# A change to a kernel

A Trainium2 kernel in raw Bass. Each change is traced through the code before it is run; then its result is given, and at the end why.

## The inputs

From the reference program:

~~~python
D_MODEL = 1024
BATCH = 1
SEQ = 256
DEPTH = 1
MEM_LEN = 256
HEAD_DIM = 64
LRU_WIDTH = D_MODEL // 2
LRU_BLOCKS = 8
LRU_BLOCK_W = LRU_WIDTH // LRU_BLOCKS
CONV_W = 4
LRU_C = 8.0
MOBA_HEADS = 4
MOBA_WIDTH = MOBA_HEADS * HEAD_DIM
MOBA_BLOCK = 256
MOBA_TOPK = 3
Q_CHUNK = 128
MEM_HEADS = 4
MEM_WIDTH = MEM_HEADS * HEAD_DIM
MIX_WIDTH = LRU_WIDTH + MOBA_WIDTH + MEM_WIDTH
IN_WIDTH = 2 * LRU_WIDTH + 3 * MOBA_WIDTH + MEM_WIDTH
D_FF = ((8 * D_MODEL // 3 + 127) // 128) * 128
NORM_EPS = 1e-6
DEPTH_2 = 2
CHUNK = 64
Q_BLOCK = 128
EPS = 1e-6
MAX_OFFSET = 4096
HG_HEADS = 4
HG_DK = 128
HG_DV = 128
HG_WIDTH = HG_HEADS * HG_DV
MLA_HEADS = 8
MLA_NOPE = 64
MLA_ROPE = 32
MLA_V = 64
MLA_Q_LORA = 384
MLA_KV_LORA = 256
MLA_DQK = MLA_NOPE + MLA_ROPE
MLA_WIDTH = MLA_HEADS * MLA_V
ROPE_BASE = 10000.0
N_EXPERTS = 16
N_GROUPS = 4
EXPERTS_PER_GROUP = N_EXPERTS // N_GROUPS
TOPK_GROUPS = 1
TOP_K = 2
D_EXPERT = 512
IN_COLS = int(sum(IN_SIZES))
_drawn_inputs = setup_inputs
def setup_inputs(seed=0):
    out = dict(first_inputs(seed))
    for name, value in second_inputs(seed + 1).items():
        if name != "x":
            out[name + "_2"] = value
    return out
def setup_inputs(seed=0):
    import zlib
    import numpy as np
    out = dict(_drawn_inputs(seed))
    spreads = {}
    factors = {'ffn1_norm': 3.167,
     'mix_norm': 4.784,
     'mem_norm': 8.0,
     'lru_a_b': 27.211,
     'lru_x_b': 21.348,
     'moba_q_norm': 6.528,
     'moba_k_norm': 4.124,
     'mem_q_norm': 5.165,
     'mem_k_norm': 8.0,
     'ffn2_norm': 3.191,
     'norm1_g_2': 4.068,
     'hg_lb_logits_2': 4.631,
     'hg_norm_g_2': 29.069,
     'q_norm_g_2': 21.704,
     'kv_norm_g_2': 19.268,
     'final_g_2': 8.724,
     'lru_conv_b': 3.359,
     'norm2_g_2': 8.0,
     'router_bias_2': 8.0}
    for name, (base, spread) in spreads.items():
        noise = np.random.default_rng([zlib.crc32(name.encode()), seed]).standard_normal(out[name].shape)
        drawn = base * np.exp(spread * noise) if base else spread * noise
        out[name] = __import__('jax').numpy.asarray(drawn.astype(out[name].dtype))
    for name, factor in factors.items():
        out[name] = (out[name] * factor).astype(out[name].dtype)
    return out
~~~

## The kernel

This version passes the check below. Parts that the changes do not touch are left out, as marked.

~~~python
from contextlib import ExitStack
import numpy as np
import concourse.bass as bass
from concourse import mybir
F32 = mybir.dt.float32
F32R = mybir.dt.float32r
I32 = mybir.dt.int32
U8 = mybir.dt.uint8
ALU = mybir.AluOpType
ACT = mybir.ActivationFunctionType
AX = mybir.AxisListType
P = 128
SEQ = 256
T = SEQ // P
D = 1024
KC = D // P
# ... lines 17 to 23 left out
HGH, DK = 4, 128
# ... lines 25 to 27 left out
NE, NG, EPG, DE = 16, 4, 4, 512
CHUNK = 64
FB = 256
RING = 6
TILE = 2048
LEVELS = [1, 2, 4, 8, 16, 32, 64, 128]
NEG = -1.0e30
MISC = QL + KVL + ROPE
MISC_AT = (0, FB, MISC - FB)
ADA = 6 * D
ADA_LOOP, ADA_EDGE = 1280, 512
ADA_OPS = 6 * KC
ARENA = 27200
PICKS = T * SEQ + P
# ... lines 42 to 52 stand in the diff
    if kind == "down":
        return 3 * n - 1 if c == n - 1 else 3 * c + 4
    off = {"gate": 0, "up": 1}[kind]
    return off if c == 0 else 3 * c - 1 + off
def build(nc, a):
    ctx = ExitStack()
    with ctx:
        def sb(name, shape, dt=F32):
            return ctx.enter_context(nc.sbuf_tensor("sb_" + name, shape, dt))
        def sem(name):
            return ctx.enter_context(nc.semaphore(name))
        bank = [ctx.enter_context(nc.psum_tensor(f"bank{i}", [P, 512], F32)) for i in range(8)]
        x = sb("x", [P, T, D])
        hT_at = nc.sbuf_base
# ... lines 67 to 93 left out
        ranks = sb("ranks", [P, 3, NE])
        rank = ranks[:, 0, :]
# ... lines 96 to 105 left out
        def view(at, *shape):
            n = int(np.prod(shape))
            assert at + n <= ARENA, (at, shape)
            v = arena[:, at:at + n]
            if len(shape) == 2:
                v = v.rearrange("p (a b) -> p a b", b=shape[1])
            if len(shape) == 3:
                v = v.rearrange("p (a b c) -> p a b c", b=shape[1], c=shape[2])
            if len(shape) == 4:
                v = v.rearrange("p (a b c d) -> p a b c d", b=shape[1], c=shape[2], d=shape[3])
            return v
# ... lines 117 to 189 left out
        tail_hi = rounded("tail_hi", 4096, 2, TILE)
        T_BANK, P_BANK = bank[6:8], (bank[0], bank[2])
        merged = view(16960, T, D)
        diag = view(19008, KC, P)
        oa = view(8192, T, 512)
        oa_sq = view(9216, 1024)
        h_full = tuple(z[:, :, :].rearrange("p a b -> p (a b)").rearrange("p (k s) -> p k s", k=4) for z in (small_a, small_b))
        scr = small_b[:, :, :].rearrange("p a b -> p (a b)")
        hgate = xn[:, 0, :].rearrange("p (h s) -> p h s", h=HGH)
        vh = xn[:, 1, :].rearrange("p (t c) -> p t c", t=T)
        cb = view(0, NE, SEQ)
        sel = view(4096, NE, P)
        ep = view(6144, HGH * SEQ)
        combT = view(7168, SEQ)[0:NE, :]
        xg = view(0, KC, PICKS)
        xw_quarter = view(5120, KC, QUART)
        xw_half = view(5632, KC, HALF)
        xw_last = view(5632, KC, QUART)
        xw_wide = view(6144, KC, P)
        key = view(7424, NE)
        own_key = view(7440, 1)
        own_off = view(7441, 1)
        own_rank = view(7442, 1)
        above = view(7456, NE)
        turned_order = view(7472, NE)
        order_i = view(7488, 2, NE).bitcast(I32)
        comb = view(7520, T, NE)
        combT_sparse = view(7552, SEQ)[0:NE, :]
        moe_hi = rounded("moe_hi", 10240, 3, TILE)
        xw_parts = (rounded("xw_hi", 25120, KC, P), rounded("xw_lo", 26144, KC, P))
        xn_parts = (rounded("xn_hi", 14336, T, D), rounded("xn_lo", 16384, T, D))
        ye_parts = rounded("ye_parts", 16384, 2, D)
        ahead = (view(8192, TILE), view(10240, TILE), view(12288, TILE), xn[:, :, :].rearrange("p t d -> p (t d)"))
        put = rounded("put", 18432, SEQ)
        ye_half = view(16384, 512)
        ye_quarter = view(16384, SEQ)
        put_narrow = view(18432, SEQ)
# ... lines 227 to 229 left out
        rt = dist[:, :, :].rearrange("p t (a b) -> p (t a) b", b=T * NE)
        slot_no = view(24064, T * NE)
        before = view(24096, P)
        slot_row = view(24224, PICKS)
        pick_own = view(24224, T, P)
        off_f = view(24880, 2, NE)
        own = view(24912, T * NE)
        own2 = view(24944, 3, T)
        fin = level_mask[:, :, :].rearrange("p a b -> p (a b)")
        sel_r = over("sel_r", hT_at, NE, P)
        hid, hidT_hi, hidT_lo = small_a[:, 1, :], hid_hi[:, 0, :], hid_hi[:, 1, :]
        hidT_half, hidT_quarter = small_b[:, 0, 0:SEQ], small_b[:, 0, 0:P]
        def slots_of(e):
            return P if e in WIDE else QUART if e in QUARTER else HALF
        def input_of(e):
            if e == 0:
                return xg[:, :, 0:HALF]
            return xw_half if e not in QUARTER else xw_last if e == NE - 1 else xw_quarter
        acc = bank[0:4]
        IN_BANK = [bank[n] for n in (4, 5, 0, 1, 2, 3, 6, 7)]
        two = [b[:, :].rearrange("p (a c) -> p a c", a=2) for b in bank]
        rows, row_loads = {}, []
        def param(tile, name, ap, n):
            at = sum(v[2] for v in rows.values() if v[0] == tile)
            rows[name] = (tile, at, n)
            row_loads.append((tile, at, n, ap))
        def by_row(ap):
            return ap.rearrange("a (r c) -> (a r) c", c=P)
        param(0, "ffn1", by_row(a["ffn1_norm"]), 8)
        param(0, "mix", by_row(a["mix_norm"]), 8)
        param(0, "mem", by_row(a["mem_norm"]), 8)
        param(0, "ffn2", by_row(a["ffn2_norm"]), 8)
        param(0, "n1", by_row(a["norm1_g_2"]), 16)
        param(0, "n2", by_row(a["norm2_g_2"]), 16)
        param(0, "qn", by_row(a["q_norm_g_2"]), 6)
# ... lines 265 to 368 left out
        SLOT_COUNTS = dict(
            act=(("xg_act", KC // 2), ("moe_hi", 12 * len(WIDE)), ("pick_own", NE - 1),
                 ("wide_in", len(WIDE)), ("narrow_in", len(NARROW)), ("m_silu", NE), ("m_hid_hi", NE), ("ye_hi", NE), ("pos_out", NE // 2)),
            pe=(("gathered", KC), ("pos_turned", 2), ("pos_bc", NE // 2), ("w_psum", NE), ("m_hidT", NE), ("scattered", NE), ("put_round", len(QUARTER))),
            v=(("xg_dve", KC // 2), ("moe_lo", 6 * len(WIDE)), ("wide_lo", len(WIDE)), ("posT", 4), ("w_slot", NE),
               ("m_prod", NE), ("m_hid_lo", len(WIDE)), ("put", NE), ("ye_lo", len(WIDE))))
# ... lines 375 to 382 left out
        def wide_tile(kind, e):
            return 6 * WIDE.index(e) + FIRST.index(kind)
# ... lines 385 to 404 left out
        def _(sp):
# ... lines 406 to 423 left out
            for entry in stream:
# ... lines 425 to 428 left out
                if len(entry) == 4:
# ... lines 430 to 448 left out
                    def expert_at(p, i=0):
                        return sp.value_load(order_i[0:1, 0, bass.ds(TURN * i + p, 1)], min_val=0, max_val=NE - 1)
# ... lines 451 to 459 left out
                    def turn(first, before_, i=0):
                        for p in range(first, first + TURN):
# ... lines 462 to 465 left out
                    with sp.Fori(0, (NE - 4) // TURN - 1) as i:
                        turn(2 + TURN, expert_at(1 + TURN, i), i)
# ... lines 468 to 489 left out
                def step(i, c, first=False):
                    if pos or not first:
                        load(pos + ffn_pos(n, "gate", c), gate(i, c), i)
                    load(pos + ffn_pos(n, "up", c), up(i, c), i)
                    if not first:
# ... lines 495 to 501 left out
                with sp.Fori(0, turns) as i:
# ... lines 503 to 515 left out
        def _(pool):
            done = [0]
            def link(ins):
                done[0] += 1
                ins.then_inc(s["pool_chain"], 1)
                pool.wait_ge(s["pool_chain"], done[0])
# ... lines 522 to 525 left out
            pool.affine_select(out=ident[:, :], in_=ident[:, :], compare_op=ALU.not_equal, fill=1.0,
                               base=0, pattern=[[-1, P]], channel_multiplier=1).then_inc(s["ident"], 1)
            pool.dma_start(pos_i[:, :], a["positions_2"].rearrange("a (t p) -> p (a t)", p=P),
                           allow_slow_non_contiguous=True).then_inc(s["small_loads"], 16)
            for t in range(T):
                ins = pool.iota(dist[:, t, :], [[-1, SEQ]], base=t * P, channel_multiplier=1,
                                allow_small_or_imprecise_dtypes=True)
            link(ins)
            for t in range(T):
                ins = pool.affine_select(out=dist[:, t, :], in_=dist[:, t, :], compare_op=ALU.is_ge, fill=-NEG,
                                         base=t * P, pattern=[[-1, SEQ]], channel_multiplier=1)
# ... lines 537 to 542 left out
            for n in range(16):
                ins = pool.memset(rope_t[:, 0, 0, n:n + 1], float(inv[n]))
            link(pool.memset(router[:, :, NE:], 0.0))
            for h in range(2):
                pool.dma_start(router[:, 4 * h:4 * h + 4, 0:NE],
                               a["w_router_2"].rearrange("(h p k) e -> h p k e", h=2, p=P)[h]).then_inc(s["small_loads"], 16)
            pool.dma_start(rbias[:, :], a["router_bias_2"].partition_broadcast(P)).then_inc(s["small_loads"], 16)
            pool.wait_ge(s["zeroed"], 2)
            for g, name in ((0, "lru_a_w"), (1, "lru_x_w")):
                for half in range(2):
                    w = lru_w_all[half * HD:(half + 1) * HD, g, :, half * HD:(half + 1) * HD]
                    pool.dma_start(w, a[name][0].rearrange("(c h) i j -> h i c j", h=2)[half]).then_inc(s["small_loads"], 16)
            pool.wait_ge(s["silu"], 2)
            row = dict(channel_multiplier=0, allow_small_or_imprecise_dtypes=True)
            pool.iota(ranks[:, 0, :], [[-1, NE]], base=NE, **row)
            pool.iota(ranks[:, 1, :], [[1, NE]], base=0, **row)
            link(pool.memset(ranks[:, 2, 0:1], float(NE - 1)))
            for column, n in ((half_col, HALF), (quarter_col, QUART)):
# ... lines 561 to 572 stand in the diff
            upper = []
            for n, L in enumerate(LEVELS[:-1]):
                upper.append(level_mask[:, n, :].rearrange("p (m two c) -> p m two c", two=2, c=L)[:, :, 1, :])
                ins = pool.memset(upper[n], 1.0)
            link(ins)
            for n, L in enumerate(LEVELS[:-1]):
                ins = pool.affine_select(out=upper[n], in_=upper[n], compare_op=ALU.is_ge, fill=0.0,
                                         base=0, pattern=[[-2 * L, P // (2 * L)], [0, L]], channel_multiplier=1)
            link(ins)
            for n, L in enumerate(LEVELS[:-1]):
                pool.affine_select(out=upper[n], in_=upper[n], compare_op=ALU.is_ge, fill=0.0,
                                   base=L - 1, pattern=[[2 * L, P // (2 * L)], [0, L]], channel_multiplier=-1)
            link(pool.memset(level_mask[:, 7, :], 0.0))
            pool.affine_select(out=level_mask[:, 7, :], in_=level_mask[:, 7, :], compare_op=ALU.not_equal, fill=1.0,
                               base=0, pattern=[[-1, P]], channel_multiplier=1).then_inc(s["patterns"], 1)
            for l in range(LAYERS):
                pool.wait_ge(s["x"], 16 + 8 * l)
                pool.iota(slot_row, [[1, PICKS]], base=1, channel_multiplier=0, allow_small_or_imprecise_dtypes=True)
                pool.iota(slot_col[:, 0:1], [[0, 1]], base=0, channel_multiplier=1, allow_small_or_imprecise_dtypes=True)
# ... lines 592 to 595 left out
                pool.affine_select(out=before, in_=before, compare_op=ALU.is_ge, fill=0.0, base=-1,
# ... lines 597 to 603 left out
        def _(act):
# ... lines 605 to 648 left out
            def every_token(l):
# ... lines 650 to 662 left out
                with act.Fori(0, NE - 1) as i:
# ... lines 664 to 692 left out
            def ffn(name, n, base, between=None):
# ... lines 694 to 701 left out
                def silu(i, c):
                    p = c % 2
                    act.wait_ge(tiles_used, RING * i + (pos0 + ffn_pos(n, "gate", c) + 1))
                    if base + c >= 2:
                        act.wait_ge(s["hidden"], 2 * i + (base + c - 1))
                    A(small_a[:, p, :], bank[4 + 2 * p][:, :], ACT.Silu).then_inc(s["silu"], 1)
                def hidden(i, c):
                    act.wait_ge(s["product"], 2 * i + (base + c + 1))
                    A(hid_hi[:, c % 2, :], small_a[:, c % 2, :], ACT.Copy).then_inc(s["hid_hi"], 1)
                def step(i, c):
# ... lines 712 to 716 left out
                    silu(i, c)
                split(0, 1)
                silu(0, 0)
# ... lines 720 to 724 left out
                with act.Fori(0, turns) as i:
# ... lines 726 to 729 left out
            def sparse(l):
# ... lines 731 to 733 left out
                def hi(kind, e, i=0):
                    at, j = ring_at(pos0 + tile_of(kind, e)), wide_tile(kind, e)
                    act.wait_ge(ring_full[at % RING], 16 * TURN * i + 16 * (at // RING + 1))
# ... lines 737 to 747 left out
                def window(e, i=0):
                    off = act.value_load(order_i[0:1, 1, bass.ds(TURN * i + e, 1)], min_val=0, max_val=T * SEQ)
                    act.wait_ge(s["w_psum"], TURN * i + (NE * l + e))
                    if e in WIDE:
                        A(pick_own, pick[:, :, bass.ds(off, P)].bitcast(F32), ACT.Copy).then_inc(s["pick_own"], 1)
                        A(xw_parts[0][:, :, :], xg[:, :, bass.ds(off, P)], ACT.Copy)
                        A(xw_wide, xg[:, :, bass.ds(off, P)], ACT.Copy).then_inc(s["wide_in"], 1)
                    else:
                        n = slots_of(e)
                        A(pick_own.rearrange("p t (a s) -> p t a s", s=n),
                          pick[:, :, bass.ds(off, n)].bitcast(F32).unsqueeze(2).broadcast_to([P, T, P // n, n]),
                          ACT.Copy).then_inc(s["pick_own"], 1)
                        A(input_of(e), xg[:, :, bass.ds(off, n)], ACT.Copy).then_inc(s["narrow_in"], 1)
                def silu(e, i=0):
                    n = 4 * slots_of(e)
                    consumed("g1", e, i)
                    if e:
                        act.wait_ge(s["m_prod"], TURN * i + (NE * l + e))
                    A(small_a[:, 0, 0:n], bank[4][:, 0:n], ACT.Silu).then_inc(s["m_silu"], 1)
                def hid_high(e, i=0):
                    act.wait_ge(s["m_hidT"], TURN * i + (NE * l + e + 1))
                    if e in WIDE:
                        A(hidT_hi, bank[4][:, :], ACT.Copy).then_inc(s["m_hid_hi"], 1)
                    else:
                        A(hidT_quarter if e in QUARTER else hidT_half, bank[4][:, 0:4 * slots_of(e)], ACT.Copy).then_inc(s["m_hid_hi"], 1)
                def ye_high(e, i=0):
                    consumed("d1", e, i)
                    if e:
                        act.wait_ge(s["scattered"], TURN * i + (NE * l + e))
                    if e in WIDE:
                        for half in range(2):
                            ins = A(ye_parts[:, 0, half * 512:(half + 1) * 512], bank[6 + half][:, :], ACT.Copy)
                    elif e in QUARTER:
                        ins = A(ye_quarter, bank[6][:, 0:SEQ], ACT.Copy)
                    else:
                        ins = A(ye_half, bank[6][:, :], ACT.Copy)
                    ins.then_inc(s["ye_hi"], 1)
                def pos_copies(b):
                    for n in range(4):
                        act.wait_ge(s["pos_bc"], 8 * l + 4 * b + n + 1)
                        A(pos_bc[:, 8 * b + 2 * n:8 * b + 2 * n + 2, :], two[n], ACT.Copy).then_inc(s["pos_out"], 1)
                def wide(e, i=0):
                    hi("g0", e, i)
                    ye_high(e - 1, i)
                    hi("g1", e, i)
                    hi("u1", e, i)
                    window(e + 1, i)
                    silu(e, i)
                    hi("d0", e, i)
                    hid_high(e, i)
                def half_behind_wide(e, i=0):
                    hi("d1", e - 1, i)
                    ye_high(e - 1, i)
# ... lines 801 to 806 stand in the diff
                        window(e + 1, i)
                    silu(e, i)
                    if e + 1 in WIDE:
                        hi("u0", e + 1, i)
                    hid_high(e, i)
                for k in (0, 2, 4, 6):
                    expert_input(k)
                act.wait_ge(s["order"], l + 1)
                window(1)
                silu(0)
                hid_high(0)
                ye_high(0)
                pos_copies(0)
                pos_copies(1)
# ... lines 821 to 831 stand in the diff
                act.wait_ge(s[event], run)
                for r in rows_:
                    ins = A(dst[:, r, :], src(r), ACT.Exp, bias=stat[:, 4, r:r + 1], scale=scale,
                            accum_out=stat[:, 5, r:r + 1])
                return ins
            def gain(name, off=0):
                return lambda k: col(name, off + k)
            act.wait_ge(s["zeroed"], 1)
            for tile_, at, n, ap in row_loads[0::3]:
                act.dma_start(prow[at:at + n, tile_, :], ap).then_inc(s["rows_in_hw"], 16)
            for r, name in enumerate(HEAD_GAINS[0:2]):
                for half in range(2):
                    act.dma_start(prow[heads_row + r:heads_row + r + 1, 1, half * HD:(half + 1) * HD],
                                  a[name]).then_inc(s["rows_in_hw"], 16)
# ... lines 846 to 1094 left out
        def _(pe):
# ... lines 1096 to 1103 left out
            QUARTERS = ((0, 0), (0, 1), (1, 0), (1, 1))
# ... lines 1105 to 1156 left out
            def rows_parts(name, l_parts, out, start, stop, half_done=None, by_quarter=False):
                w = (ring_tile(mix_hi(name).unsqueeze(1), 0, 1024), ring_tile(w_lo, ring_at(place[name]), 1024))
                pe.wait_ge(s["mix_lo"], split_no[name] + 1)
                if by_quarter:
                    for t, half in QUARTERS:
# ... lines 1162 to 1166 left out
                        if (t, half) != QUARTERS[-1]:
                            ins.then_inc(s["acc_quarter"], 1)
# ... lines 1169 to 1191 left out
            def rows_product(pos, lhs, out, start, stop, i=0, by_quarter=False):
                landed(pos, i)
                w = slot_view(pos, 1024)
                for t, half in QUARTERS:
# ... lines 1196 to 1199 left out
                    if by_quarter and (t, half) != QUARTERS[-1]:
                        ins.then_inc(s["acc_quarter"], 1)
                ins.then_inc(tiles_used, 1)
            def every_token(l):
# ... lines 1204 to 1214 left out
                def down(e, i=0, first=False, last=False):
                    pe.wait_ge(s[f"full_dve.{l}"], 2 * i + (2 * e + 4))
                    h = small_b[:, :, :].rearrange("p a (b s) -> p (a b) s", b=2)
                    for kh, kind in enumerate(("d0", "d1")):
                        rows_product(pos0 + tile_of(kind, e), h[:, 2 * kh:2 * kh + 2, :], acc, first and kh == 0, last and kh == 1, i)
# ... lines 1220 to 1225 left out
                down(0, first=True)
                rows("u0", 1, bank[6:8], 0)
                gate_up(1)
                with pe.Fori(0, NE - 2) as i:
# ... lines 1230 to 1233 left out
                down(NE - 1, last=True)
            def ffn(name, n, base, turned):
# ... lines 1236 to 1238 left out
                def parts(i, q, kind):
                    pe.wait_ge(s["w_lo"], RING * i + (3 * base + q + 1))
                    return ring_tile(w_hi, q, kind), ring_tile(w_lo, pos0 + q, kind)
                def first(i, c, early=False):
                    p = c % 2
                    if base + c >= 2:
                        pe.wait_ge(s["hidden"], 2 * i + (base + c - 1))
# ... lines 1246 to 1258 left out
                def second(i, c, start=False, stop=False):
                    pe.wait_ge(s["hidden"], 2 * i + (base + c + 1))
                    w = parts(i, 3 * n - 1 if stop else 3 * c + 4, 1024)
                    for t, half in QUARTERS:
                        for kk in range(2):
                            for m, (hp, wp) in enumerate(PARTS):
                                h = hid_parts[hp][:, c % 2, kk * SEQ + t * P:kk * SEQ + (t + 1) * P]
                                ins = mm(acc[2 * t + half][:, :], h, w[wp][:, kk, half * 512:(half + 1) * 512],
                                         start=start and kk == 0 and m == 0, stop=stop and kk == 1 and m == 2)
                        if stop and (t, half) != QUARTERS[-1]:
                            ins.then_inc(s["acc_quarter"], 1)
                    ins.then_inc(tiles_used, 1)
                first(0, 0, early=True)
                j0, turns = loop_shape(n)
                for c in range(1, j0):
                    first(0, c)
                    second(0, c - 1, start=c == 1)
                with pe.Fori(0, turns) as i:
                    for c in (j0, j0 + 1):
                        first(i, c)
# ... lines 1279 to 1285 left out
            def sparse(l):
                pos0 = place[f"moe.{l}"]
                W6 = 6 * len(WIDE)
# ... lines 1289 to 1301 left out
                def whole(kind, e, n, i):
                    landed(pos0 + tile_of(kind, e), i, TURN)
                    return slot_view(pos0 + tile_of(kind, e), n)
                def rows(kind, e, out, kh, i=0):
                    if e not in WIDE:
# ... lines 1307 to 1319 left out
                    pe.wait_ge(s["wide_lo"], i + (len(WIDE) * l + WIDE.index(e) + 1))
# ... lines 1321 to 1326 left out
                def weights(e, i=0):
                    if e:
                        pe.wait_ge(s["pick_own"], TURN * i + ((NE - 1) * l + e))
                        if e - 1 in WIDE:
                            pe.wait_ge(s["m_hid_lo"], i + (len(WIDE) * l + WIDE.index(e - 1) + 1))
                        else:
                            pe.wait_ge(s["m_hid_hi"], TURN * i + (NE * l + e))
                    for t in range(T):
                        if e:
                            ins = mm(bank[4][:, 0:1], pick_own[:, t, :], comb[:, t, bass.ds(TURN * i + e, 1)], start=t == 0, stop=t == T - 1)
                        else:
                            for c in range(2):
                                ins = mm(bank[4][c * HALF:(c + 1) * HALF, 0:1], pick[:, t, 0:HALF].bitcast(F32),
                                         rt[:, 15, t * NE:t * NE + 1], start=t == 0, stop=t == T - 1)
                    ins.then_inc(s["w_psum"], 1)
                def down(e, i=0):
                    pe.wait_ge(s["m_hid_hi"], TURN * i + (NE * l + e + 1))
                    if e not in WIDE:
                        if e in QUARTER:
                            for kh, kind in enumerate(("d0", "d1")):
                                w = whole(kind, e, 1024, i)
                                for kk in range(2):
                                    for c in range(4):
                                        ins = mm(bank[6][c * QUART:(c + 1) * QUART, 0:SEQ],
                                                 hidT_quarter[:, (2 * kh + kk) * QUART:(2 * kh + kk + 1) * QUART],
# ... lines 1352 to 1362 left out
                        return
                    pe.wait_ge(s["m_hid_lo"], i + (len(WIDE) * l + WIDE.index(e) + 1))
                    h = [z.rearrange("p (k s) -> p k s", k=4) for z in (hidT_hi, hidT_lo)]
                    for kh, kind in enumerate(("d0", "d1")):
                        w = parts(kind, e, 1024, i)
                        for kk in range(2):
                            for m, (hp, wp) in enumerate(PARTS):
                                for half in range(2):
                                    ins = mm(bank[6 + half][:, :], h[hp][:, 2 * kh + kk, :], w[wp][:, kk, half * 512:(half + 1) * 512],
                                             start=kh == 0 and kk == 0 and m == 0, stop=kh == 1 and kk == 1 and m == 2)
                        ins.then_inc(tiles_used, 1)
                def scatter(e, i=0, first=False, last=False):
                    pe.wait_ge(s["put"], TURN * i + (NE * l + e + 1))
                    pe.wait_ge(s["ye_hi"], TURN * i + (NE * l + e + 1))
# ... lines 1377 to 1391 stand in the diff
                        return
                    for t in range(T):
                        if e in WIDE:
                            for hl in range(2):
                                for half in range(2):
                                    ins = mm(acc[2 * t + half][:, :], put[:, t * P:(t + 1) * P], ye_parts[:, hl, half * 512:(half + 1) * 512],
                                             start=first and hl == 0, stop=last and hl == 1)
                        else:
                            for c in range(2):
                                ins = mm(acc[2 * t + c][:, :], put_narrow[c * HALF:(c + 1) * HALF, t * P:(t + 1) * P],
                                         ye_half[c * HALF:(c + 1) * HALF, :], start=first, stop=last)
                    ins.then_inc(s["scattered"], 1)
                def turn_hidden(e, i=0):
                    pe.wait_ge(s["m_prod"], TURN * i + (NE * l + e + 1))
                    for j in range(slots_of(e) // QUART):
# ... lines 1407 to 1416 left out
                def gate_up(e, i=0):
                    pe.wait_ge(s["w_slot"], TURN * i + (NE * l + e + 1))
# ... lines 1419 to 1421 left out
                def expert(e, i=0):
                    rows("u0", e, bank[5], 0, i)
                    weights(e, i)
                    down(e - 1, i)
                    gate_up(e, i)
                    scatter(e - 1, i)
                    turn_hidden(e, i)
                gather()
                pe.wait_ge(s["xg_act"], (KC // 2) * l + 1)
                weights(0)
# ... lines 1432 to 1440 left out
                ins.then_inc(s["pos_turned"], 1)
                turn_hidden(0)
                pe.wait_ge(s["posT"], 4 * l + 3)
                for t in range(T):
                    ins = mm(bank[7][:, t * NE:(t + 1) * NE], combT_sparse[:, t * P:(t + 1) * P], turned_order[0:NE, :],
                             start=True, stop=True)
                ins.then_inc(s["pos_turned"], 1)
                down(0)
                spread(0)
                rows("u0", 1, bank[5], 0)
                spread(1)
                pe.wait_ge(s["posT"], 4 * (l + 1))
                weights(1)
                gate_up(1)
# ... lines 1455 to 1463 stand in the diff
                scatter(NE - 1, last=True)
                pe.wait_ge(s["scattered"], NE * (l + 1))
                pe.sem_inc(s["acc_quarter"], 1)
            def ada_sums(l, out):
                pe.wait_ge(s["ada_sum"], ADA_OPS * (l + 1))
                for n, (row, half) in enumerate((4 * q + r, half) for q in range(3) for half in range(2) for r in range(4)):
                    g = 32 * (row % 4)
                    m = 2 * row + half
                    ins = mm(out[g:g + 32, half * FB:(half + 1) * FB], row_pick[:, 12 - row:44 - row], ada_cols(m),
                             start=n < 4, stop=n >= 16, skip_group_check=True)
                ins.then_inc(s["ada_turned"], 1)
            def ada_turn(l, out):
                pe.wait_ge(s["ada_rows"], l + 1)
                pe.wait_ge(s["small_in"], 1)
# ... lines 1478 to 1500 left out
            pe.wait_ge(s["product"], n1)
# ... lines 1502 to 1597 left out
            for l in range(LAYERS):
# ... lines 1599 to 1743 left out
                for n in range(2):
                    rows_parts(f"br_a{n}.{l}", [z[:, 2 * n:2 * n + 2, :] for z in oaT_parts], acc, n == 0, n == 1,
# ... lines 1746 to 1753 left out
                for n in range(4):
                    pe.wait_ge(s["mT_dve"], 4 * l + n + 1)
                    rows_parts(f"w_out{n}.{l}", [z[:, 2 * n:2 * n + 2, :] for z in mT_parts], acc, n == 0, n == 3,
# ... lines 1757 to 1792 left out
                with pe.If(fits_ < 1):
# ... lines 1794 to 1805 left out
                    pe.sem_inc(s["acc_quarter"], 4)
# ... lines 1807 to 1812 left out
        def _(v):
            done = [0]
            def link(ins):
                done[0] += 1
                ins.then_inc(s["dve_chain"], 1)
                v.wait_ge(s["dve_chain"], done[0])
# ... lines 1819 to 1823 left out
            def inverse_root(n, width, meanwhile=None, first=0):
                sums, mean, root, inv, fix = [stat[:, q, first:first + n] for q in (0, 1, 2, 3, 6)]
# ... lines 1826 to 1880 left out
            def every_token(l):
# ... lines 1882 to 1893 left out
                with v.Fori(0, NE - 1) as i:
# ... lines 1895 to 1922 left out
            def ffn_begin(name, base):
                slot = place[name] % RING
                for half in range(2):
                    v.wait_ge(s["w_hi"], 6 * base + half + 1)
# ... lines 1927 to 1929 left out
            def ffn(name, n, base, between=(), behind=KC):
                pos0 = place[name]
                def split(i, q):
                    for half in range(2):
                        v.wait_ge(s["w_hi"], 2 * RING * i + (2 * (3 * base + q) + half + 1))
# ... lines 1935 to 1938 left out
                def product(i, c):
                    p = c % 2
                    v.wait_ge(s["silu"], 2 * i + (base + c + 1))
                    v.wait_ge(tiles_used, RING * i + (pos0 + ffn_pos(n, "up", c) + 1))
                    tt(small_a[:, p, :], small_a[:, p, :], bank[5 + 2 * p][:, :], M).then_inc(s["product"], 1)
                def hidden(i, c):
                    p = c % 2
                    v.wait_ge(s["hid_hi"], 2 * i + (base + c + 1))
# ... lines 1947 to 1965 left out
                def step(i, c, meanwhile=lambda n: None):
# ... lines 1967 to 1969 left out
                    product(i, c - 1)
# ... lines 1971 to 1984 left out
                with v.Fori(0, turns) as i:
# ... lines 1986 to 1989 left out
                product(0, n - 1)
# ... lines 1991 to 1994 left out
            def sparse(l):
                pos0 = place[f"moe.{l}"]
                def lo(kind, e, i=0):
                    slot, j = ring_at(pos0 + tile_of(kind, e)) % RING, wide_tile(kind, e)
                    for half in range(2):
                        v.wait_ge(s["moe_hi"], 12 * i + (12 * len(WIDE) * l + 2 * j + half + 1))
# ... lines 2001 to 2007 left out
                def wide_input(e, i=0):
                    v.wait_ge(s["wide_in"], i + (len(WIDE) * l + WIDE.index(e) + 1))
                    tt(xw_parts[1][:, :, :], xw_wide, xw_parts[0][:, :, :].bitcast(F32), ALU.subtract).then_inc(s["wide_lo"], 1)
                def weights(e, i=0):
                    v.wait_ge(s["w_psum"], TURN * i + (NE * l + e + 1))
                    cp(w_slot, bank[4][:, 0:1]).then_inc(s["w_slot"], 1)
                def product(e, i=0):
                    n = 4 * slots_of(e)
                    v.wait_ge(s["w_slot"], TURN * i + (NE * l + e + 1))
                    v.wait_ge(s["m_silu"], TURN * i + (NE * l + e + 1))
                    v.wait_ge(tiles_used, STEP * i + (pos0 + tile_of("u1", e) + 1))
                    stt(hid[:, 0:n], small_a[:, 0, 0:n], w_slot, bank[5][:, 0:n], M, M).then_inc(s["m_prod"], 1)
                def hid_low(e, i=0):
                    v.wait_ge(s["m_hid_hi"], TURN * i + (NE * l + e + 1))
                    tt(hidT_lo, bank[4][:, :], hidT_hi.bitcast(F32), ALU.subtract).then_inc(s["m_hid_lo"], 1)
                def puts(e, i=0):
                    if e:
                        v.wait_ge(s["scattered"], TURN * i + (NE * l + e))
                    else:
                        v.wait_ge(s["pos_out"], 8 * l + 8)
                    out, slots = (put[:, :], slot_col) if e in WIDE else (put_narrow, quarter_col if e in QUARTER else half_col)
                    ts(out, pos_bc[:, bass.ds(TURN * i + e, 1), :], slots, None, ALU.is_equal).then_inc(s["put"], 1)
                def ye_low(e, i=0):
                    v.wait_ge(s["ye_hi"], TURN * i + (NE * l + e + 1))
                    for half in range(2):
                        c = slice(half * 512, (half + 1) * 512)
                        ins = tt(ye_parts[:, 1, c], bank[6 + half][:, :], ye_parts[:, 0, c].bitcast(F32), ALU.subtract)
                    ins.then_inc(s["ye_lo"], 1)
                def wide(e, i=0):
                    weights(e, i)
                    puts(e - 1, i)
                    lo("g0", e, i)
                    lo("g1", e, i)
                    lo("u1", e, i)
                    product(e, i)
                    lo("d0", e, i)
                    hid_low(e, i)
                def half_behind_wide(e, i=0):
                    weights(e, i)
                    lo("d1", e - 1, i)
# ... lines 2048 to 2053 stand in the diff
                    if e + 1 in WIDE:
                        wide_input(e + 1, i)
                    product(e, i)
                    if e + 1 in WIDE:
                        lo("u0", e + 1, i)
                for k in (1, 3, 5, 7):
                    expert_input(k)
                weights(0)
                order_row(bank[6])
                v.wait_ge(s["routed"], 3 * l + 3)
                cp(sel_r[0:NE, :, :], turned_order[0:NE, :].unsqueeze(2).broadcast_to([NE, NE, P])).then_inc(s["posT"], 1)
                product(0)
                v.wait_ge(s["pos_turned"], 3 * l + 2)
                cp(posT[0:NE, :], bank[0][0:NE, 0:SEQ]).then_inc(s["posT"], 1)
                cp(combT_sparse, bank[0][0:NE, SEQ:2 * SEQ]).then_inc(s["posT"], 1)
                v.wait_ge(s["pos_turned"], 3 * l + 3)
                cp(comb.rearrange("p t e -> p (t e)"), bank[7][:, 0:T * NE]).then_inc(s["posT"], 1)
# ... lines 2071 to 2081 stand in the diff
            def quarter_done():
                quarters[0] += 1
                v.wait_ge(s["acc_quarter"], quarters[0])
            def add_to_x(scale, whole_done, out=acc, behind_first=lambda half: None):
                for t, half in ((0, 0), (0, 1), (1, 0), (1, 1)):
                    if t and half:
                        mean_square(0)
                        whole_done()
                    else:
                        quarter_done()
                    xs = x[:, t, half * 512:(half + 1) * 512]
                    stt(xs, out[2 * t + half][:, :], scale, xs, M, AD).then_inc(s["x"], 1)
                    if t == 0:
                        behind_first(half)
            def add_gated_to_x(whole_done):
                for t, half in ((0, 0), (0, 1), (1, 0), (1, 1)):
# ... lines 2098 to 2103 left out
                    link(tt(xn[:, t, c], acc[2 * t + half][:, :], gbc[:, c], M))
# ... lines 2105 to 2124 left out
            def rope_angles():
# ... lines 2126 to 2135 left out
                for n, quarter in ((0, 0.25), (1, 0.0)):
                    link(ts(rope_t[:, 2], rope_t[:, 1], 1 / two_pi, quarter, M, AD))
# ... lines 2138 to 2142 left out
                    link(ts(rope_t[:, 7], rope_t[:, 6], quarter * two_pi, 3.1415925, AD, ALU.min))
# ... lines 2144 to 2230 left out
            inverse_root(16, HD, lambda: taps(2), first=16)
# ... lines 2232 to 2312 left out
            for l in range(LAYERS):
# ... lines 2314 to 2391 left out
                def span(n, L):
# ... lines 2393 to 2401 left out
                    else:
# ... lines 2403 to 2405 left out
                        wide = lambda z: z.broadcast_to([P, HGH, CHUNK])
                        both = stat[:, 7, 16:16 + HGH].unsqueeze(2)
                        cp(dst[:, :, 2, :], src[:, :, 2, :])
                        tt(dst[:, :, 3, :], src[:, :, 3, :], wide(end(2)), AD)
                        tt(dst[:, :, 1, :], src[:, :, 1, :], wide(end(1)), ALU.subtract)
                        link(tt(both, end(0), end(1), AD))
                        ins = tt(dst[:, :, 0, :], src[:, :, 0, :], wide(both), ALU.subtract)
# ... lines 2413 to 2514 left out
                for t in range(T):
# ... lines 2516 to 2519 left out
                    for half_ in range(2):
                        c = slice(half_ * 512, half_ * 512 + 512)
                        ins = stt(merged[:, t, c], G[:, t, 0, c], 1.0, acc[2 * t + half_][:, :], AD, M)
# ... lines 2523 to 2591 left out
                tt(rt[:, 5, 8:9], most[:, len(WIDE):len(WIDE) + 1], rt[:, 5, 12:13], ALU.max)
                ts(rt[:, 5, 16:16 + NE - 2], count[:, 2:NE], float(QUART), None, ALU.is_gt)
                link(tt(off_f[:, 1, :], off_f[:, 0, :], count, ALU.subtract))
                v.tensor_reduce(rt[:, 5, 10:11], rt[:, 5, 16:16 + NE - 2], AX.X, AD)
                ts(rt[:, 5, 9:10], most[:, 0:1], float(P), None, ALU.is_le)
                link(stt(rows3(own), rows3(bank[1][:, 0:2 * NE]), 1.0, off_f[:, 1:2, :].broadcast_to([P, T, NE]), AD, AD))
                link(stt(rt[:, 5, 11:12], rt[:, 5, 10:11], float(len(WIDE) + N_HALF - 1), rt[:, 5, 9:10], ALU.is_le, M))
                stt(fits[:, 0:1], rt[:, 5, 8:9], float(HALF), rt[:, 5, 11:12], ALU.is_le, M).then_inc(s["fits"], 1)
                stt(key[:, 2:NE], count[:, 2:NE], float(NE), rank[:, 2:NE], M, AD)
# ... lines 2601 to 2616 left out
                ts(turned_order, ranks[:, 2, :], own_rank, None, ALU.is_equal).then_inc(s["routed"], 1)
# ... lines 2618 to 2664 left out
~~~

## The check

Each version is built for the chip and then run in the instruction-level simulator with its race detector on. The run must end, and the outputs must be finite and agree with the reference within bounds. A version can fail by a data race, a semaphore race, a deadlock, NaN or inf, wrong values, a read of memory that it has not written, or a refusal by the build. The simulator fills memory that was never written with NaN and refuses most reads of bytes that still belong to an earlier tile.

## Change 1, to the kernel above

~~~diff
--- before.py
+++ after.py
@@ -42,11 +42,12 @@
 ORDER = ("u0", "d0", "d1", "g0", "g1", "u1")
 FIRST = ("u0", "g0", "g1", "u1", "d0", "d1")
 HALF, QUART = P // 2, P // 4
-WIDE = (3, 6, 9, 12)
+WIDE = (5, 8, 11)
 NARROW = tuple(p for p in range(1, NE) if p not in WIDE)
-QUARTER = (2, 5, 8, 11, 14, 15)
+QUARTER = (2, 4, 7, 10, 13, 15)
 N_HALF = len(NARROW) - len(QUARTER)
 TURN = 3
+TURN_0, TURNS = 4, 3
 STEP = 6 * TURN
 AHEAD = 4
 def ffn_pos(n, kind, c):
@@ -561,12 +562,11 @@
                 for g in range(P // n):
                     link(pool.iota(column[g * n:(g + 1) * n, :], [[0, 1]], base=0, channel_multiplier=1,
                                    allow_small_or_imprecise_dtypes=True))
-            n_wide = len(WIDE)
-            pool.memset(ranks[:, 2, 1:2], float(NE - 2))
-            for p, first in ((2, n_wide + N_HALF - 1), (3, 0), (4, n_wide)):
-                ins = pool.iota(ranks[:, 2, p::TURN], [[1, len(range(p, NE, TURN))]], base=first, **row)
-            link(ins)
-            pool.memset(ranks[:, 2, NE - 1:NE], float(NE - 3))
+            n_wide, n_half = len(WIDE), N_HALF - 1
+            for p, first in ((TURN_0, n_wide + n_half), (TURN_0 + 1, 0), (TURN_0 + 2, n_wide + 1)):
+                pool.iota(ranks[:, 2, p:p + TURN * TURNS:TURN], [[1, TURNS]], base=first, **row)
+            for p, of_count in ((1, NE - 2), (2, NE - 5), (3, n_wide), (13, NE - 4), (14, n_wide + n_half - 1), (15, NE - 3)):
+                pool.memset(ranks[:, 2, p:p + 1], float(of_count))
             pool.memset(level_mask[:, 0:7, :], 0.0)
             link(pool.memset(chunk_seg[:, :], 1.0))
             pool.memset(chunk_seg[:, :].rearrange("p (m c) -> p m c", c=CHUNK)[:, :, 0:1], 0.0)
@@ -801,6 +801,11 @@
                     window(e + 1, i)
                     silu(e, i)
                     hid_high(e, i)
+                def half(e):
+                    ye_high(e - 1)
+                    window(e + 1)
+                    silu(e)
+                    hid_high(e)
                 def quarter(e, i=0):
                     ye_high(e - 1, i)
                     if e < NE - 1:
@@ -821,11 +826,14 @@
                 window(2)
                 silu(1)
                 hid_high(1)
-                with act.Fori(0, (NE - 4) // TURN) as i:
-                    quarter(2, i)
-                    wide(3, i)
-                    half_behind_wide(4, i)
-                quarter(14)
+                quarter(2)
+                half(3)
+                with act.Fori(0, TURNS) as i:
+                    quarter(TURN_0, i)
+                    wide(TURN_0 + 1, i)
+                    half_behind_wide(TURN_0 + 2, i)
+                quarter(13)
+                half(14)
                 quarter(15)
                 ye_high(15)
             def softmax_exp(event, run, src, dst, rows_, scale):
@@ -1377,15 +1385,15 @@
                     if e in WIDE:
                         pe.wait_ge(s["ye_lo"], i + (len(WIDE) * l + WIDE.index(e) + 1))
                     if e in QUARTER:
-                        for n in range(2):
-                            for t in range(T):
-                                for half in range(2):
-                                    c = 2 * half + n
-                                    ins = mm(acc[2 * t + half][:, n * SEQ:(n + 1) * SEQ], put_narrow[c * QUART:(c + 1) * QUART, t * P:(t + 1) * P],
-                                             ye_quarter[c * QUART:(c + 1) * QUART, :], start=first, stop=last and n == 1)
-                                    if last and n == 1 and (t, half) != QUARTERS[-1]:
-                                        ins.then_inc(s["acc_quarter"], 1)
-                            if n == 0:
+                        for turn_ in range(2):
+                            for t, half in QUARTERS:
+                                n = turn_ ^ t
+                                c = 2 * half + n
+                                ins = mm(acc[2 * t + half][:, n * SEQ:(n + 1) * SEQ], put_narrow[c * QUART:(c + 1) * QUART, t * P:(t + 1) * P],
+                                         ye_quarter[c * QUART:(c + 1) * QUART, :], start=first, stop=last and turn_ == 1)
+                                if last and turn_ == 1 and (t, half) != QUARTERS[-1]:
+                                    ins.then_inc(s["acc_quarter"], 1)
+                            if turn_ == 0:
                                 ins.then_inc(s["put_round"], 1)
                                 pe.wait_ge(s["put_round"], i + (len(QUARTER) * l + QUARTER.index(e) + 1))
                         ins.then_inc(s["scattered"], 1)
@@ -1455,9 +1463,12 @@
                 pe.wait_ge(s["pos_out"], 8 * l + 8)
                 scatter(0, first=True)
                 turn_hidden(1)
-                with pe.Fori(0, (NE - 4) // TURN) as i:
-                    for e in (2, 3, 4):
+                expert(2)
+                expert(3)
+                with pe.Fori(0, TURNS) as i:
+                    for e in range(TURN_0, TURN_0 + TURN):
                         expert(e, i)
+                expert(13)
                 expert(14)
                 expert(15)
                 down(NE - 1)
@@ -2048,6 +2059,10 @@
                     puts(e - 1, i)
                     ye_low(e - 1, i)
                     product(e, i)
+                def half(e):
+                    weights(e)
+                    puts(e - 1)
+                    product(e)
                 def quarter(e, i=0):
                     weights(e, i)
                     puts(e - 1, i)
@@ -2071,11 +2086,14 @@
                 weights(1)
                 puts(0)
                 product(1)
-                with v.Fori(0, (NE - 4) // TURN) as i:
-                    quarter(2, i)
-                    wide(3, i)
-                    half_behind_wide(4, i)
-                quarter(14)
+                quarter(2)
+                half(3)
+                with v.Fori(0, TURNS) as i:
+                    quarter(TURN_0, i)
+                    wide(TURN_0 + 1, i)
+                    half_behind_wide(TURN_0 + 2, i)
+                quarter(13)
+                half(14)
                 quarter(15)
                 puts(NE - 1)
             quarters = [0]
~~~

### Trace

1. The hunks, in order.
 - Constants: `WIDE` (3,6,9,12) becomes (5,8,11). `QUARTER` becomes (2,4,7,10,13,15). `TURN_0, TURNS = 4, 3` is new.
 - Pool: `ranks[:, 2, :]` is filled by three strided iotas and six memsets, with fewer links.
 - ACT: new `half(e)`, touching bank 4, bank 6, `pick_own`, the `xw_*` inputs, `small_a` and `small_b`.
 - ACT schedule: `quarter(2)`, `half(3)`, loop over 4,5,6, then `quarter(13)`, `half(14)`, `quarter(15)`.
 - PE `scatter`, quarter branch: new order over `acc` banks 0-3, with `put_round`, `acc_quarter`, `scattered`.
 - PE schedule: experts 2, 3, loop, 13, 14, 15.
 - DVE: new `half(e)`, touching `w_slot`, `put_narrow`, `hid`.
 - DVE schedule: the same shape as on ACT.

2. Position classes. The loop covers 4,5,6 / 7,8,9 / 10,11,12. Wide is 5,8,11; quarter is 2,4,7,10,13,15; half is 0,1,3,6,9,12,14. `NARROW` has 12 members, so `N_HALF` is 6. Within the loop each offset keeps its class on every trip. `window(e + 1, i)` from position 6 names 7, which is quarter; on the last trip it stands for 13, also quarter.

3. Ranks. `n_wide` = 3 and `n_half` = 5. Positions 4,7,10 get 8,9,10; 5,8,11 get 0,1,2; 6,9,12 get 4,5,6. The memsets give 1→14, 2→11, 3→3, 13→12, 14→7, 15→13, and column 0 keeps 15. All of 0..15 appear once. Ranks 0-2 are wide, 3-7 half and 8-13 quarter. The printed `fits` test agrees: `most[:, len(WIDE):...]` is the fourth largest, compared to HALF, and at most 3+5 = 8 counts may exceed QUART. The unlinked Pool writes touch disjoint columns: 4:13:3 gives 4,7,10 and 6:15:3 gives 6,9,12. No write depends on another.

4. Wide semaphores. `wide_lo` is awaited at `i + (len(WIDE) * l + WIDE.index(e) + 1)`. With e=5 that is 1, 2, 3 for i=0,1,2. The total, `len(WIDE)`, is 3, and `SLOT_COUNTS` scales with it. `moe_hi` advances 12 per trip, which is one wide expert with six tiles of two halves. These agree.

5. Three-beat counts. `TURN * i + (NE * l + e)` for `w_psum` reaches 4,7,10 for e=4, and expert 13 then waits for 13. `put_round` has indices 0 for e=2, 1+i for e=4 (targets 2,3,4), then 5 for 13 and 6 for 15. Six quarter experts give six increments.

6. Scatter order. Could `n = turn_ ^ t` leave a column half out or put two row tiles into one bank?
 - Round 0: (0,0) uses c=0 in bank 0; (0,1) uses c=2 in bank 1; (1,0) uses n=1, c=1 in bank 2; (1,1) uses c=3 in bank 3.
 - Round 1: c=1 in bank 0, c=3 in bank 1, c=0 in bank 2, c=2 in bank 3.
 Each bank gets both column halves. The Trainium skill's PSUM page says that two TensorE writes from different row tiles of one tiling mode into one bank × quadrant collide. Here one round uses four distinct banks, and between rounds stands `pe.wait_ge(s["put_round"], ...)` on an increment attached to the round's last matmul. TensorE matmuls complete in program order, so the round is over. For `last`, `acc_quarter` is incremented in round 1, after both halves of that bank. This closes.

7. New `half(3)` on ACT: `ye_high(2)`, `window(4)`, `silu(3)`, `hid_high(3)`. DVE: `weights(3)`, `puts(2)`, `product(3)`. No wide neighbour follows, so no `u0` rounding or `wide_input` is due. The last quarter before the loop's wide is 4, whose body handles `e + 1 in WIDE`. `puts` runs once per expert: 2 inside `half(3)`, 13 inside `half(14)`, 14 inside `quarter(15)`, then `puts(NE - 1)`. Complete.

8. Input buffers. `input_of` is unchanged: `return xw_half if e not in QUARTER else xw_last if e == NE - 1 else xw_quarter`. In arena columns, `xw_quarter` is 5120..5375 (8×32), `xw_half` is 5632..6143 (8×64), `xw_last` is 5632..5887, and `xw_wide` is 6144..7167. `window(e + 1)` fills the next input while expert e is multiplied, so neighbours need different storage. By pairs: 0 xg / 1 half; 1 half / 2 quarter; 2 / 3 half; 3 / 4 quarter; 4 / 5 wide; 5 / 6 half; 6 / 7 quarter; 12 half / 13 quarter; 13 quarter / 14 half. All are disjoint. The pair 14 / 15 is half at 5632..6143 and `xw_last` at 5632..5887: overlapping. Before the change 14 was quarter at 5120, so `xw_last` was separate.

9. Is the window(15) write ordered after the reads of expert 14? ACT in `half(14)` runs `ye_high(13)`, then `window(15)`, then `silu(14)`.
 - `ye_high(13)` waits `consumed("d1", 13)` and `scattered` at 13 (scatter of 12). PE meets both by the end of `down(13)`.
 - `window(15)` waits `act.wait_ge(s["w_psum"], NE * l + 15)`, which is met by `weights(14)`.
 - PE in `expert(14)` is: `rows("u0", 14)`, `weights(14)`, `down(13)`, `gate_up(14)`, `scatter(13)`, `turn_hidden(14)`.
 So every ACT wait before the write is met before `gate_up(14)` starts. `gate_up(14)` multiplies g0, g1 and u1 by the expert's input, whose only printed store for position 14 is `xw_half`. The ACT wait on `consumed("g1", 14)` stands in `silu(14)`, after the write.

10. Might another wait hold ACT? `value_load` of `order_i` reads it into a register, and `order_i` is not rewritten by expert 14. `gate_up(14)` waits `w_slot` at 15, which DVE raises after `weights(14)`; it does not wait for ACT's window and does not hold ACT. PE is not ordered before ACT either, so ACT writes 5632..5887 while PE streams from it. The bodies of `rows` and `gate_up` are partly left out, but a wait added on the PE side could not delay ACT, and the input of position 14 must be what `window(14)` wrote.

11. Could the overlap be harmless because half layout and last layout match? `xw_half` has 64 columns per k, `xw_last` 32, with other tokens. The bytes differ, and a race detector flags the pair whatever the values.

12. Does this path execute? It needs `fits_` to be 1; otherwise `pe.If(fits_ < 1)` takes `every_token`, which touches none of this. The counts come from the routing and cannot be computed here. The narrower wide set (fourth largest at most 64) makes fallback somewhat likelier, though a schedule for three wide experts suggests that the inputs fit.

13. Remaining places. Ring tiles per expert stay six and `STEP` is 18, a multiple of RING. The sp loop has `(NE - 4) // TURN - 1` = 2 printed trips after position 4, independent of widths. `hidT_half` and `hidT_quarter` share `small_b` as before, with rewrites held by `m_hidT` after `down(e-1)` on PE. No hang is seen.

14. Weighing. Counts, ranks and scatter close. The one fault is the `xw_last` / `xw_half` overlap at 14→15, a write-after-read between ACT and PE that no wait orders. The forecast is a data race, with the remaining chance on fallback routing.

Verdict before the run: it fails with a data race (chance of passing: 10 in 100).

### Result

The version failed with a data race.

~~~text
RaceCondition: Single-core race (core 0)
READ(sb_arena) without proper synchronization with prior op WRITE(sb_arena) which is Activation instruction #623, but this READ is only synchronized with Activation instructions through #620.
Prior Instruction I-2471 : ACT Activation out=[dt.float32@sb_arena_set+5632:[[27200, 128], [1, 256]]] in=[dt.float32@sb_arena_set:R[Activation_tmp_2469][[27200, 128], [640, 8], [1, 32]], 0, 1, 0] func=ActivationFunctionType.Copy  update:S[narrow_in]++1
Current Instruction I-8092 :  PE Matmult wait:S[ring_full5]>=512 out=[dt.float32@bank4_set:[[512, 64], [1, 256]]] in=[dt.float32@sb_ring_set+10240:[[12288, 128], [1, 256]], dt.float32@sb_arena_set+5632:[[27200, 128], [1, 64]]] start_tensor_calc=True stop_tensor_calc=False tile_size=(128, 64) tile_position=(0, 0) 
~~~

## Trying a fix

Steps 8 to 10 found it. ACT I-2471 copies 8 rows of 32 to column 5632, `xw_last`, as `window(15)` does; PE I-8092 reads 64 columns there, position 14's `xw_half`. Its synchronization reaches only Activation #620, short of #623. Position 15 needs columns that 14 does not read.

~~~diff
--- before.py
+++ after.py
@@ -246,5 +246,5 @@
             if e == 0:
                 return xg[:, :, 0:HALF]
-            return xw_half if e not in QUARTER else xw_last if e == NE - 1 else xw_quarter
+            return xw_half if e not in QUARTER else xw_quarter
         acc = bank[0:4]
         IN_BANK = [bank[n] for n in (4, 5, 0, 1, 2, 3, 6, 7)]
~~~

Position 15 now takes 5120 to 5375, clear of `xw_half`. The earlier reader there is position 13; `window(15)` waits for the `w_psum` increment of `weights(14)`, which PE issues after `gate_up(13)`, so that reuse is ordered. No count or space total moves. What is left is a use of `xw_last` in a left-out line, or a second fault in the last experts that the race hid. Both look unlikely. Chance of passing: 89 in 100.

The patched version passed the check.

The run confirms that position 15 can use `xw_quarter`: the race is gone and no second fault appears; the patched version was not run on a chip. The patch cures the fault by separating the storage of 14 and 15. It adds no wait and keeps the prefetch in `half(14)` and the whole change. `xw_last` stays defined, with no printed use. The risk named for left-out lines did not show in the check.

## Why change 1 failed

Engines that nothing orders must not write and read the same bytes; the Trainium skill's architecture page calls unsynchronised concurrent access to one memory a real hazard. Before the change, position 14 was a quarter expert in `xw_quarter` at 5120..5375, which kept it apart from `xw_last`. A chip would be harmed: expert 14 could be multiplied by expert 15's tokens (not run).

The trace in hindsight. Steps 8 to 10 decided it. Step 13 is false where it says "`(NE - 4) // TURN - 1` = 2 printed trips": 12 // 3 - 1 is 3. Step 5 says "indices" and then "5 for 13 and 6 for 15"; the indices are 4 and 5, while 5 and 6 are the targets. Neither touches the finding. Steps 9 and 10 rested on a partly left-out `gate_up` body; the message confirms a read of 64 columns at 5632 into bank4. Step 12's doubt about fallback is settled, since the race was reported in the sparse path. The patched version passed, so no second fault stood behind the race in this check.

To carry over. When a change reassigns positions to size classes that pick staging buffers, recompute the buffer of every adjacent pair, special cases for the last position included. Where two overlap, check that the prefetching write is ordered after the last read of the earlier one, directly or through other waits. The same check is due where a buffer is reused further on, as position 15 now reuses that of position 13.
